# A change to a kernel

A Trainium2 kernel in Tile. Each change is traced through the code before it is run; then its result is given, and at the end why.

## The inputs

From the reference program:

~~~python
D_MODEL = 1024
BATCH = 1
SEQ = 512
DEPTH = 2
N_MIXERS = 2
SSM_GROUP = 16
SSM_GROUPS = D_MODEL // SSM_GROUP
SSM_STATE = 64
CONV_WIDTH = 3
FFN_HIDDEN = ((8 * D_MODEL + 3 * 256 - 1) // (3 * 256)) * 256
N_SSM_LAYERS = (DEPTH + 1) // 2
N_CONV_LAYERS = DEPTH // 2
RMS_EPS = 1e-6
DT_MIN = 1e-3
DT_MAX = 1e-1
N_ATTN_LAYERS = (DEPTH + 1) // 2
N_HGRN_LAYERS = DEPTH // 2
ATTN_HEAD_DIM = 64
ATTN_HEADS = D_MODEL // ATTN_HEAD_DIM
DILATED_PATTERNS = ((128, 1), (512, 4), (2048, 16))
N_GROUPS = len(DILATED_PATTERNS)
ROPE_THETA = 10000.0
HGRN_EXPAND = 128
HGRN_HEADS = D_MODEL // HGRN_EXPAND
HGRN_DK = HGRN_EXPAND
HGRN_DV = D_MODEL // HGRN_HEADS
HGRN_CHUNK = 64
D_FF = 4 * D_MODEL
LN_EPS = 1e-5
DEEPNORM_ALPHA = (2 * DEPTH) ** 0.25
DEEPNORM_BETA = (8 * DEPTH) ** -0.25
F32 = jnp.float32
_drawn_inputs = setup_inputs
def setup_inputs(seed=0):
    out = dict(first_inputs(seed))
    for name, value in second_inputs(seed + 1).items():
        if name != "x":
            out[name + "_2"] = value
    return out
def setup_inputs(seed=0):
    import zlib
    import numpy as np
    out = dict(_drawn_inputs(seed))
    spreads = {}
    factors = {'norm1_g': 4.498,
     'norm2_g': 6.319,
     'b_ada': 2.91,
     'ssm_a_re': 64.0,
     'ssm_a_im': 47.384,
     'ssm_log_step': 55.64,
     'ssm_b_re': 64.0,
     'ssm_b_im': 64.0,
     'ssm_c_re': 64.0,
     'ssm_c_im': 64.0,
     'final_g': 2.819,
     'hgrn_norm_g_2': 24.077,
     'lb_logits_2': 8.0}
    for name, (base, spread) in spreads.items():
        noise = np.random.default_rng([zlib.crc32(name.encode()), seed]).standard_normal(out[name].shape)
        drawn = base * np.exp(spread * noise) if base else spread * noise
        out[name] = __import__('jax').numpy.asarray(drawn.astype(out[name].dtype))
    for name, factor in factors.items():
        out[name] = (out[name] * factor).astype(out[name].dtype)
    return out
~~~

## The kernel

This version passes the check below. Parts that the changes do not touch are left out, as marked.

~~~python
# ... lines 1 to 4 stand in the diff
from concourse import mybir
from concourse._compat import with_exitstack
F32 = mybir.dt.float32
R32 = mybir.dt.float32r
I32 = mybir.dt.int32
AF = mybir.ActivationFunctionType
OP = mybir.AluOpType
PSUM = bass.MemoryType.PSUM
S = 512
D = 1024
KT = 8
RMS_EPS = 1e-6
LN_EPS = 1e-5
MAGIC = 12582912.0
def dap(t, off, pat):
    return bass.AP(tensor=t.tensor, offset=t.offset + off, ap=pat)
def make_consts():
    import numpy as np
    f = np.float32
    ident = np.eye(128, dtype=f)
    p = np.arange(128)
    one = np.ones((128, 1), f)
    ct = {
        "ident": ident,
        "sw": np.roll(ident, 64, axis=1),
        "sws": np.roll(ident, 64, axis=1) * np.where(p < 64, -1.0, 1.0).astype(f)[:, None],
        "sg": np.where(p < 64, -1.0, 1.0).astype(f)[:, None],
        "gs": np.where(p < 64, 1.0, -1.0).astype(f)[:, None],
        "hpi": one * f(math.pi / 2),
        "cm": one * (np.arange(64) != 0).astype(f)[None],
        "ci": one * np.arange(64, dtype=f)[None],
# ... lines 36 to 44 left out
    ct["m1"] = np.concatenate([prev, cur], 1)
    ct["m23"] = np.concatenate([cur, p3], 1)
# ... lines 47 to 51 left out
    ct["rst"] = one * (np.arange(512) % 64 != 0).astype(f)[None]
    offs, cols, o = {}, [], 0
    for k, v in ct.items():
        offs[k] = (o, v.shape[1])
        cols.append(v)
        o += v.shape[1]
    return np.ascontiguousarray(np.concatenate(cols, 1).astype(f)), offs
def make_rope():
    import numpy as np
# ... lines 61 to 63 left out
    ang = np.arange(S, dtype=f)[None, :] * inv[:, None]
# ... lines 65 to 69 left out
ROPE_ARR = make_rope()
VROWS0 = [("c", 8), ("norm1_g", 16), ("b_ada", 96)]
VROWS1 = [("norm2_g", 16), ("final_g", 8), ("conv_w", 24), ("hgrn_norm_g_2", 8), ("lb_logits_2", 16)]
VROWS2 = [("ln_mix_g_2", 16), ("ln_mix_b_2", 16), ("ln_ffn_g_2", 16), ("ln_ffn_b_2", 16)]
@with_exitstack
def body(ctx, tc, a, out, dbg=None, stop=None):
    nc = tc.nc
    V, A, P, T = nc.vector, nc.scalar, nc.gpsimd, nc.tensor
    const = ctx.enter_context(tc.tile_pool(name="const", bufs=1))
    act_p = ctx.enter_context(tc.tile_pool(name="act", bufs=1))
    raw_p = ctx.enter_context(tc.tile_pool(name="raw", bufs=3))
# ... lines 81 to 83 left out
    def psum(**cfg):
        es = stack()
        pool = es.enter_context(tc.tile_pool(name="ps_" + "_".join(cfg), bufs=1, space=PSUM, reuse_waits="tile"))
        for k, v in cfg.items():
            pools[k] = (pool, v)
        return es
    def pst(tag, shape=(128, 512)):
        pool, n = pools[tag]
        return pool.tile(list(shape), F32, name="ps_" + tag, tag="ps_" + tag, bufs=n)
    cmap = {}
    def load_consts(pool, first, last, eng=nc.scalar, **kw):
        o0 = CONST_OFF[first][0]
        o1 = sum(CONST_OFF[last])
# ... lines 97 to 101 left out
    def C(n):
        return cmap[n]
    xT = act_p.tile([128, KT, S], F32, name="xT")
    hhi = hlo = None
# ... lines 106 to 120 left out
    for i, nm in enumerate(("ssm_a_re", "ssm_a_im")):
# ... lines 122 to 130 left out
    for i, nm in enumerate(("ssm_b_re", "ssm_b_im")):
# ... lines 132 to 134 left out
        for nm, r in rows:
            eng.dma_start(rt[o:o + r, :], dap(a[nm], 0, [[128, r], [1, 128]]))
            o += r
    def rows_to_cols(rt, rows, i, tag="t"):
        n = sum(r for _, r in rows)
        pt = pst(tag)
# ... lines 141 to 144 left out
        for nm, r in rows:
# ... lines 146 to 148 left out
    for i, nm in enumerate(("ssm_c_re", "ssm_c_im")):
        nc.gpsimd.dma_start(crow[:, :, i, :], dap(a[nm], 0, [[64, 128], [64 * 128, 8], [1, 64]]))
    nc.gpsimd.dma_start(drow, dap(a["ssm_d"], 0, [[0, 128], [16, 64], [1, 16]]))
    ident = C("ident")
# ... lines 153 to 157 left out
    def load_x():
        for i, xt in enumerate(xtok):
            for j in range(2):
                pt = pst("x" if j else "t")
# ... lines 162 to 164 left out
    def load_raw(W, k0, nk, c0, ncol, M):
        raw = raw_p.tile([128, nk, ncol], F32, name="raw", tag="raw")
        nc.sync.dma_start(raw, dap(W, k0 * 128 * M + c0, [[M, 128], [128 * M, nk], [1, ncol]]))
        return raw
    mods = const.tile([128, 2, 48], F32, name="mods")
    def ada_pe(layer, m0, m1):
        for b in range(m0 // 2, m1 // 2):
            raw = raw_p.tile([128, 8, 256], F32, name="raw", tag="raw")
# ... lines 173 to 178 left out
            pt = pst("x")
# ... lines 180 to 185 left out
        for _ in range(n):
            if fillers:
                fillers.pop(0)()
    def ada_dve(layer, m0, m1):
        def one(b):
            def go():
                raw = raw_p.tile([128, 8, 256], F32, name="raw", tag="raw")
                nc.sync.dma_start(raw, dap(a["w_ada"], layer * D * 6 * D + b * 256, [[6 * D, 128], [128 * 6 * D, 8], [1, 256]]))
                acc = tm.tile([128, 256], F32, name="ada_acc", tag="ada_acc")
                V.tensor_scalar(acc, raw[:, 0, :], c_act[:, 0:1], None, op0=OP.mult)
                for k in range(1, 8):
                    V.scalar_tensor_tensor(acc, raw[:, k, :], c_act[:, k:k + 1], acc, op0=OP.mult, op1=OP.add)
                pt = pst("st")
                for s in range(2):
                    T.matmul(pt[:, s:s + 1], acc[:, s * 128:(s + 1) * 128], ones[:, 0:1], start=True, stop=True)
                o = layer * 48 + 2 * b
                V.tensor_tensor(mods[:, layer, 2 * b:2 * b + 2], pt[:, 0:2], VC["b_ada"][:, o:o + 2], op=OP.add)
            return go
        fillers.extend(one(b) for b in range(m0 // 2, m1 // 2))
# ... lines 205 to 211 left out
    def rstd_bc(ssum, ts, eps, inv=None, tag="st"):
        t0, n = ts
        nt = n // 128
        pt = pst(tag)
# ... lines 216 to 224 left out
        V.tensor_tensor(t, r, r, op=OP.mult)
        V.scalar_tensor_tensor(t, t, -0.5, v, op0=OP.mult, op1=OP.mult)
        V.scalar_tensor_tensor(r, t, 1.5, r, op0=OP.add, op1=OP.mult)
# ... lines 228 to 231 left out
    def accum_sq(ssum, m, ts, src):
        t0, n = ts
        dst = ssum[:, t0:t0 + n]
# ... lines 235 to 240 left out
    def split(hi, lo, src):
        A.copy(hi, src)
        V.tensor_tensor(lo, src, hi.bitcast(F32), op=OP.subtract)
# ... lines 244 to 248 left out
    def s5():
        rows_to_cols(vrow0, VROWS0, 0)
        A.activation(c_act, VC["c"], AF.Silu)
        def tiny(nm, n=64, pool=p1):
            return pool.tile([128, n], F32, name=nm)
        pt = pst("t")
# ... lines 255 to 300 left out
        A.activation(cs, ab, AF.Sin, scale=-1.0, bias=C("hpi"))
# ... lines 302 to 339 left out
        def swap(dst, src, eng=V):
# ... lines 341 to 368 left out
        V.tensor_scalar(th8, th, 8.0, None, op0=OP.mult)
# ... lines 370 to 409 left out
        def out_tables(f):
            g = slice(8 * f, 8 * f + 8)
            ft = pp.tile([128, 8, 8, 16], F32, name="ft", bufs=2)
            for i in range(2):
# ... lines 414 to 417 left out
                P.tensor_tensor(ft2, c2[:, gs, None, :].to_broadcast([128, 4, 8, 16]), bc(pim_, slice(1, 9), gs), op=OP.mult)
# ... lines 419 to 427 left out
        ssum = p1.tile([128, S], F32, name="w1t", tag="w1t", bufs=1)
        for k in range(KT):
            accum_sq(ssum, k, (0, S), xT[:, k, :])
        rb = rstd_bc(ssum, (0, S), RMS_EPS, tag="t")
        rbs = pp.tile([128, S], F32, name="rbs")
        A.copy(rbs, rb)
        ph1.close()
        psB.close()
        psC = psum(sD=1, sE=1, sF=1)
        hp_ = ctx.enter_context(tc.tile_pool(name="hh", bufs=1, side="right", reuse_waits="tile"))
        nonlocal hhi, hlo
        hhi = hp_.tile([128, KT, S], R32, name="hhi")
        hlo = hp_.tile([128, KT, S], R32, name="hlo")
        ps2 = pre.enter_context(tc.tile_pool(name="pre2", bufs=2, reuse_waits="tile"))
        def fg(x):
            return x.rearrange("p g c -> p (g c)")
        def rot(dst, src, sr, cr, op):
            rb_ = ps2.tile([128, 8, 64], F32, name="rb", bufs=1)
            tt(rb_, src, sr)
            q = pst("sB", (128, 8, 64))
            T.matmul(fg(q), C("sws"), fg(rb_), start=True, stop=True)
            tt(dst, src, cr)
            tt(dst, dst, q, op)
        def slab(f):
            g = slice(8 * f, 8 * f + 8)
# ... lines 453 to 455 left out
            A.activation(hf, hf, AF.Identity, bias=mod(0, 0)[:, f:f + 1])
            hc = ps2.tile([64, 8, 8, 16], F32, name="hc", bufs=1)
            for j in range(2):
                p = pst("sF" if j else "sA", (64, 4, 8, 16))
                for i in range(4):
                    T.transpose(p[:, i].rearrange("p g h -> p (g h)"), h[:, :, 7 - (4 * j + i)], ident)
                A.copy(hc[:, :, 4 * j:4 * j + 4, :].rearrange("p g l h -> p l g h"), p)
            ang, rn = (ps2.tile([128, 8, 64], F32, name=nm, bufs=1) for nm in ("ang", "rn"))
            sr, cr = (ps2.tile([128, 8, 64], F32, name=nm) for nm in ("sr", "cr"))
            tt(ang, w8[:, g][:, :, None].to_broadcast([128, 8, 64]), C("ci")[:, None, :].to_broadcast([128, 8, 64]))
            V.tensor_scalar(rn, ang, MAGIC, None, op0=OP.add)
            V.scalar_tensor_tensor(ang, rn, -MAGIC, ang, op0=OP.add, op1=OP.subtract)
            A.activation(sr, ang, AF.Sin, scale=-6.2831845)
            A.activation(rn, ang, AF.Abs)
            A.activation(cr, rn, AF.Sin, scale=-6.2831845, bias=C("hpi"))
            d0 = ps2.tile([128, 8, 64], F32, name="d0", bufs=1)
            P.tensor_tensor(d0, r8[:, g][:, :, None].to_broadcast([128, 8, 64]),
                            C("cm")[:, None, :].to_broadcast([128, 8, 64]), op=OP.mult)
            p = pst("sE", (128, 8, 64))
            for i in range(8):
                T.transpose(p[:, i, :], hc[:, i].rearrange("p l h -> p (l h)"), ident[0:64, 0:64])
            U = ps2.tile([128, 8, 64], F32, name="U", bufs=3)
            A.copy(U, p)
            yield
            p = pst("sB", (128, 8, 64))
# ... lines 481 to 489 left out
            ft = Ft[f]
            Y = ps2.tile([64, 8, 8, 16], F32, name="Y", bufs=1)
            for j in range(2):
                p = pst("sC", (64, 4, 8, 16))
                for i in range(4):
                    gi = 4 * j + i
                    T.matmul(p[:, i], U[:, gi, :], TT[:, :, 8 * f + gi, :], start=True, stop=False)
                    T.matmul(p[:, i], sp[:, gi, 0:64], ft[:, gi], start=False, stop=True)
                A.copy(Y[:, :, 4 * j:4 * j + 4, :].rearrange("p l g h -> p g l h"), p)
            p = pst("sD", (128, 8, 64))
            for l in range(8):
                T.transpose(p[:, l, :], Y[:, l].rearrange("p g h -> p (g h)"), ident[0:64, 0:64])
            y = ps2.tile([128, S], F32, name="y", bufs=1)
            A.activation(y.rearrange("p (c l) -> p l c", l=8), p, AF.Gelu_apprx_tanh)
            split(hhi[:, f, :], hlo[:, f, :], y)
            if f + 2 < 8:
                out_tables(f + 2)
            if stop == "s5":
                nc.sync.dma_start(dbg[:, f, :], y)
            yield
        pipeline([slab(f) for f in range(8)], 3)
        return psC
    psC = s5()
    psC.close()
# ... lines 514 to 520 stand in the diff
    if stop == "s5":
        return
    sm = ctx.enter_context(tc.tile_pool(name="sm", bufs=2, reuse_waits="tile"))
    wsp = ctx.enter_context(tc.tile_pool(name="wsp", bufs=3, reuse_waits="tile"))
    mixs = stack()
# ... lines 526 to 534 stand in the diff
        for k in range(0, nk, st):
            sl = slice(k, min(nk, k + st))
# ... lines 537 to 542 stand in the diff
        ps = pst("mm")
        cs = slice(sub * 128, sub * 128 + 128)
        for k in range(nk):
            h, l = xh[:, kx + k, t0:t0 + n], xl[:, kx + k, t0:t0 + n]
            T.matmul(ps[:, 0:n], hi[:, k, cs], h, start=(k == 0), stop=False)
            T.matmul(ps[:, 0:n], hi[:, k, cs], l, start=False, stop=False)
            T.matmul(ps[:, 0:n], lo[:, k, cs], h, start=False, stop=(k == nk - 1))
        return ps[:, 0:n]
    def run(blocks, xh, xl, kx, nk, k0=0, first=0, halves=HALF):
        if first:
            ld = [load(W, M, k0, nk, c0) for W, M, c0, _ in blocks[:first]]
            for ts in halves:
                for (W, M, c0, cb), w in zip(blocks[:first], ld):
                    for s in range(2):
                        cb(s, mm(w, s, xh, xl, kx, nk, ts), ts)
        for W, M, c0, cb in blocks[first:]:
            w = load(W, M, k0, nk, c0)
            pump()
            for s in range(2):
                cb(s, mm(w, s, xh, xl, kx, nk, FULL[0]), FULL[0])
    def chunks(nkt):
        sizes = [6] * ((nkt - 4) // 6)
        while sum(sizes) < nkt:
            sizes.append(4)
        assert sum(sizes) == nkt
        return [(sum(sizes[:i]), n) for i, n in enumerate(sizes)]
    def out_gemm(W, off, src, nkt, upd, done, feed=None):
        ch = chunks(nkt)
        W = dap(W, off, [[1, 1]])
        nch = len(ch)
        def part(c):
            k0, nk = ch[c]
            xh, xl, kx = src(c)
            last = c == nch - 1
            if not last:
                for b in range(4):
                    w = load(W, D, k0, nk, b * 256)
                    for s in range(2):
                        upd(2 * b + s, mm(w, s, xh, xl, kx, nk, FULL[0]), FULL[0], c, last)
            else:
                ld = [load(W, D, k0, nk, b * 512, 512) for b in range(2)]
                for ts in HALF:
                    for m in range(8):
                        upd(m, mm(ld[m // 4], m % 4, xh, xl, kx, nk, ts), ts, c, last)
                    done(ts)
        return ch, part
    def upd_gate(gcol, ssum):
        def upd(m, ps, ts, c, last):
            t0, n = ts
            x = xT[:, m, t0:t0 + n]
            V.scalar_tensor_tensor(x, ps, gcol[:, m:m + 1], x, op0=OP.mult, op1=OP.add)
            if last:
                accum_sq(ssum, m, ts, x)
        return upd
    def rms_to_h(gcol, shcol, ssum, ts, eps=RMS_EPS):
        t0, n = ts
        sl = slice(t0, t0 + n)
        rb = rstd_bc(ssum, ts, eps)
        for k in range(KT):
            t = sm.tile([128, n], F32, name="nt", tag="nt")
            V.scalar_tensor_tensor(t, xT[:, k, sl], gcol[:, k:k + 1], rb, op0=OP.mult, op1=OP.mult)
            A.activation(hhi[:, k, sl], t, AF.Identity, bias=shcol[:, k:k + 1])
            V.scalar_tensor_tensor(hlo[:, k, sl], t, shcol[:, k:k + 1], hhi[:, k, sl].bitcast(F32),
                                   op0=OP.add, op1=OP.subtract)
    def dump(nm):
        if stop == nm:
# ... lines 609 to 611 left out
    def ffn(w_in, w_in_off, w_out, w_out_off, F, gated, upd, done):
        Min = 2 * F if gated else F
        Wi = dap(w_in, w_in_off, [[1, 1]])
        hid = {}
        ch, part = out_gemm(w_out, w_out_off, lambda c: (hid[c][0], hid[c][1], 0), F // 128, upd, done)
        def up(c, first):
            k0, nk = ch[c]
            hi = hid_p.tile([128, 6, S], R32, name="hidh", tag="hidh")
            lo = hid_p.tile([128, 6, S], R32, name="hidl", tag="hidl")
            hid[c] = (hi, lo)
            blocks = []
            b = 0
            while b < nk:
                nb = min(2, nk - b)
                if gated:
# ... lines 627 to 631 left out
                    def cb_u(s, ps, ts, sil=sil, b=b):
                        sl = slice(ts[0], ts[0] + ts[1])
                        t = sil.pop((s, ts))
                        V.tensor_tensor(t, t, ps, op=OP.mult)
                        split(hi[:, b + s, sl], lo[:, b + s, sl], t)
                    blocks.append(((k0 + b) * 128, nb, cb_g))
                    blocks.append((F + (k0 + b) * 128, nb, cb_u))
                else:
                    def cb(s, ps, ts, b=b):
                        sl = slice(ts[0], ts[0] + ts[1])
# ... lines 642 to 648 left out
            ld = [load(Wi, Min, 0, 8, c0, nb * 128) for c0, nb, _ in blocks[:nf]]
# ... lines 650 to 677 left out
    def mix_add(m, ts, t):
        t0, n = ts
# ... lines 680 to 709 left out
    hid_p = tm = main.enter_context(tc.tile_pool(name="hid", bufs=2, reuse_waits="tile"))
    for ts in HALF:
# ... lines 712 to 722 left out
    def conv_blocks(Wc):
        st = {}
        def cb_c(s, ps, ts):
            t = tm.tile([128, ts[1]], F32, name="silu", tag="silu", bufs=4)
            A.copy(t, ps)
            st["c", s, ts] = t
        def mk_v(b):
            def cb_v(s, ps, ts):
                if (b, s) not in st:
                    cv = cv_p.tile([128, 2 + S], F32, name="cv", bufs=3)
                    V.memset(cv[:, 0:2], 0.0)
                    st[b, s] = cv
                V.tensor_tensor(st[b, s][:, 2 + ts[0]:2 + ts[0] + ts[1]], st.pop(("c", s, ts)), ps, op=OP.mult)
            return cb_v
        def mk_b(b):
            def cb_b(s, ps, ts):
                m = 2 * b + s
                if m % 4 == 0:
                    hid[m // 4] = tuple(hid_p.tile([128, 6, S], R32, name=n, tag=n) for n in ("hidh", "hidl"))
                hi, lo = hid[m // 4]
                cv = st.pop((b, s))
                t = cv_p.tile([128, S], F32, name="cvt")
                A.activation(t, cv[:, 2:2 + S], AF.Identity, scale=cw[:, 16 + m:17 + m])
                V.scalar_tensor_tensor(t, cv[:, 1:1 + S], cw[:, 8 + m:9 + m], t, op0=OP.mult, op1=OP.add)
                V.scalar_tensor_tensor(t, cv[:, 0:S], cw[:, m:m + 1], t, op0=OP.mult, op1=OP.add)
                V.tensor_tensor(t, t, ps, op=OP.mult)
                split(hi[:, m % 4, :], lo[:, m % 4, :], t)
            return cb_b
        bl = []
        for b in range(4):
            bl += [(Wc, 3 * D, D + b * 256, cb_c), (Wc, 3 * D, 2 * D + b * 256, mk_v(b)), (Wc, 3 * D, b * 256, mk_b(b))]
        return bl
    run(conv_blocks(dap(a["conv_w_in"], 0, [[1, 1]])), hhi, hlo, 0, 8, first=2)
    pump(len(fillers))
    ch, part = out_gemm(a["conv_w_out"], 0, lambda c: (hid[c][0], hid[c][1], 0), 8, upd_gate(mod(1, 2), ss2),
                        lambda ts: rms_to_h(gain[1, 4], mod(1, 3), ss2, ts))
    for c in range(2):
        part(c)
# ... lines 761 to 763 left out
    def final_rms(ts):
        t0, n = ts
        sl = slice(t0, t0 + n)
        rb = rstd_bc(ss3, ts, RMS_EPS)
        for k in range(KT):
            V.scalar_tensor_tensor(xT[:, k, sl], xT[:, k, sl], VC["final_g"][:, k:k + 1], rb, op0=OP.mult, op1=OP.mult)
            split(hhi[:, k, sl], hlo[:, k, sl], xT[:, k, sl])
    ffn(a["w_ffn_in"], D * 2 * FH, a["w_ffn_out"], FH * D, FH, True, upd_gate(mod(1, 5), ss3), final_rms)
    main.close()
# ... lines 773 to 775 left out
    def upd_deep(zsum, ncall):
        cnt = {}
        def upd(m, ps, ts, c, last):
            t0, n = ts
            sl = slice(t0, t0 + n)
            x = xT[:, m, sl]
# ... lines 782 to 785 left out
            if last:
                if m == 0:
                    V.tensor_copy(zsum[:, sl], x)
                else:
                    V.tensor_tensor(zsum[:, sl], zsum[:, sl], x, op=OP.add)
        return upd
    def layer_norm(gcol, bcol, zsum, ssq, ts, to_h=True):
        t0, n = ts
        sl = slice(t0, t0 + n)
        nt = n // 128
        pt = pst("st")
        for j in range(nt):
            T.matmul(pt[:, j:j + 1], zsum[:, t0 + j * 128:t0 + (j + 1) * 128], inv_d, start=True, stop=True)
        mu = sm.tile([128, 4], F32, name="ln_mu", tag="ln_mu")
        V.tensor_copy(mu[:, 0:nt], pt[:, 0:nt])
        mb = pst("st")
        for j in range(nt):
            T.matmul(mb[:, j * 128:(j + 1) * 128], mu[:, j:j + 1].to_broadcast([128, 128]), ident, start=True, stop=True)
        for k in range(KT):
            V.tensor_tensor(xT[:, k, sl], xT[:, k, sl], mb[:, 0:n], op=OP.subtract)
            accum_sq(ssq, k, ts, xT[:, k, sl])
        rb = rstd_bc(ssq, ts, LN_EPS)
        for k in range(KT):
            x = xT[:, k, sl]
            V.scalar_tensor_tensor(x, x, gcol[:, k:k + 1], rb, op0=OP.mult, op1=OP.mult)
            if to_h:
                A.activation(hhi[:, k, sl], x, AF.Identity, bias=bcol[:, k:k + 1])
                V.scalar_tensor_tensor(hlo[:, k, sl], x, bcol[:, k:k + 1], hhi[:, k, sl].bitcast(F32),
                                       op0=OP.add, op1=OP.subtract)
# ... lines 815 to 820 stand in the diff
    rope = ap_.tile([128, 2, S], F32, name="rope", bufs=1)
    nc.scalar.dma_start(rope, a["rope"])
    DA = 3 * 3 * D
    Wa = dap(a["attn_w_in_2"], 0, [[1, 1]])
    zs, zq = new_ssum(), new_ssum()
    upd_a = upd_deep(zs, 4)
# ... lines 827 to 944 stand in the diff
            V.tensor_tensor(e2, mst2[:, :, :, 0], mx, op=OP.subtract)
            A.activation(e1, e1, AF.Exp, scale=0.125)
            A.activation(e2, e2, AF.Exp, scale=0.125)
            V.tensor_tensor(z, e1, pm[:, :, :, 1], op=OP.mult)
            V.tensor_tensor(f2, e2, mst2[:, :, :, 1], op=OP.mult)
            V.tensor_tensor(z, z, f2, op=OP.add)
# ... lines 951 to 959 stand in the diff
            f1 = sm8("jf1")
            V.tensor_copy(f1, pf)
# ... lines 962 to 996 stand in the diff
    m2 = stack()
    hid_p = tm = m2.enter_context(tc.tile_pool(name="hid2", bufs=2, reuse_waits="tile"))
    FF = a["ffn_w_up_2"].shape[2]
    zs, zq = new_ssum(), new_ssum()
    ffn(a["ffn_w_up_2"], 0, a["ffn_w_down_2"], 0, FF, False, upd_deep(zs, 0),
        lambda ts, zs=zs, zq=zq: layer_norm(vcol("ln_ffn_g_2", 0), vcol("ln_ffn_b_2", 0), zs, zq, ts))
    if dump("ffnb0"):
        return
    m2.close()
    hg = stack()
    hp = hg.enter_context(tc.tile_pool(name="hg", bufs=2, reuse_waits="tile"))
    hid_p = hg.enter_context(tc.tile_pool(name="hid3", bufs=1, reuse_waits="tile"))
    Wh = dap(a["hgrn_w_in_2"], 0, [[1, 1]])
    lbc = const.tile([128, 8], F32, name="lbc")
    olb = const.tile([128, 8], F32, name="olb")
    lt = VC["lb_logits_2"]
    lm = hp.tile([128, 8], F32, name="lm", bufs=1)
    le = hp.tile([128, 2, 8], F32, name="le", bufs=1)
    V.tensor_tensor(lm, lt[:, 0:8], lt[:, 8:16], op=OP.max)
    for i in range(2):
        V.tensor_tensor(le[:, i], lt[:, 8 * i:8 * i + 8], lm, op=OP.subtract)
    A.activation(le, le, AF.Exp)
    V.tensor_tensor(lm, le[:, 0], le[:, 1], op=OP.add)
    V.reciprocal(lm, lm)
    V.tensor_tensor(lbc, le[:, 1], lm, op=OP.mult)
    V.tensor_tensor(olb, le[:, 0], lm, op=OP.mult)
    inv_k = const.tile([128, 1], F32, name="inv_k")
    V.memset(inv_k, 1.0 / 128)
    aT = []
    for i in range(2):
        t = hp.tile([128, 4, 128], F32, name=f"aT{i}", bufs=1)
        P.memset(t, 0.0)
        aT.append(t)
    load_consts(hp, "tri", "rst", bufs=1)
    tri = C("tri").bitcast(I32)
    rst = C("rst")
    hid = {}
    psG.close()
    psG = psum(mm=3, ka=2, ho=1, kv=1, st=1)
    def hgrn_pair(b, first):
        wq = load(Wh, 3 * D, 0, 8, b * 256)
        wf = load(Wh, 3 * D, 0, 8, D + b * 256)
        w2 = lambda nm, **k: hp.tile([128, 2, S], F32, name=nm, **k)
        qs, ke, sg = w2("hq"), w2("hk"), w2("hsg", bufs=1)
        for ts in (HALF if first else FULL):
            sl = slice(ts[0], ts[0] + ts[1])
            for s in range(2):
                A.activation(qs[:, s, sl], mm(wq, s, hhi, hlo, 0, 8, ts), AF.Silu)
            for s in range(2):
                ps = mm(wf, s, hhi, hlo, 0, 8, ts)
                A.activation(sg[:, s, sl], ps, AF.Sigmoid)
                A.activation(ke[:, s, sl], ps, AF.Sigmoid, scale=-1.0)
        wv = load(Wh, 3 * D, 0, 8, 2 * D + b * 256)
        v = hp.tile([128, 4, 256], F32, name="hv")
        for t in range(4):
            ps = pst("mm")[:, 0:256]
            for k in range(8):
                h, l = (x[:, k, nat_tile(t)] for x in (hhi, hlo))
# ... lines 1055 to 1057 left out
            A.copy(v[:, t], ps)
        for s in range(2):
            m = 2 * b + s
            if m % 4 == 0:
                hid[m // 4] = tuple(hid_p.tile([128, 4, S], R32, name=n) for n in ("hidh", "hidl"))
            hi, lo = hid[m // 4]
            t = hp.tile([128, S], F32, name="hf")
# ... lines 1065 to 1069 left out
            ex = hp.tile([128, S], F32, name="hx")
            dec = hp.tile([128, 8], F32, name="hdec")
            A.activation(ex, bf, AF.Exp)
            A.activation(dec, bb[:, :, 63], AF.Exp)
            qd = hp.tile([128, S], F32, name="hqd")
            V.tensor_tensor(qd, qs[:, s], ex, op=OP.mult)
            ex2 = hp.tile([128, S], F32, name="hx")
            A.activation(ex2, bf, AF.Exp, scale=-1.0)
            V.tensor_scalar(ke[:, s], ke[:, s], olb[:, m:m + 1], None, op0=OP.mult)
            kd = hp.tile([128, S], F32, name="hkd", bufs=1)
            V.tensor_tensor(kd, ke[:, s], ex2, op=OP.mult)
            ex3 = hp.tile([128, 8, 64], F32, name="hx")
            V.tensor_tensor(ex3, bb[:, :, 63:64].to_broadcast([128, 8, 64]), bb, op=OP.subtract)
            A.activation(ex3, ex3, AF.Exp)
            kk = ex3.rearrange("p c i -> p (c i)")
            V.tensor_tensor(kk, kk, ke[:, s], op=OP.mult)
            kps = pst("ka", (128, 4, 128))
            for t_ in range(4):
                T.transpose(kps[:, t_], kk[:, nat_tile(t_)], ident)
            kt = hp.tile([128, 4, 128], F32, name="hkt", bufs=1)
            A.copy(kt, kps)
            aps = pst("ka", (128, 4, 128))
# ... lines 1092 to 1097 left out
            st = None
            for c in range(8):
                t_, hf = c // 2, c % 2
                rows = slice(64 * hf, 64 * hf + 64)
# ... lines 1102 to 1105 left out
                if c < 7:
# ... lines 1107 to 1113 left out
                    st = ns
# ... lines 1115 to 1122 left out
    ch, part = out_gemm(a["hgrn_w_out_2"], 0, lambda c: (hid[c][0], hid[c][1], 0), 8, upd_deep(zs2, 0),
# ... lines 1124 to 1129 left out
    psG = psum(mm=5, st=3)
# ... lines 1131 to 1135 left out
    hid_p = tm = m3.enter_context(tc.tile_pool(name="hid4", bufs=2, reuse_waits="tile"))
# ... lines 1137 to 1155 left out
def kernel(**inputs):
# ... lines 1157 to 1161 left out
    for name in _INS:
        v = _np.ascontiguousarray(inputs[name])
        arrays[f"in_{name}_dram"] = v
        args[name] = nc.dram_tensor(f"in_{name}_dram", v.shape, mybir.dt.from_np(v.dtype), kind="ExternalInput").ap()
    arrays["in_consts_dram"] = CONST_ARR
    args["consts"] = nc.dram_tensor("in_consts_dram", CONST_ARR.shape, F32, kind="ExternalInput").ap()
    arrays["in_rope_dram"] = ROPE_ARR
    args["rope"] = nc.dram_tensor("in_rope_dram", ROPE_ARR.shape, F32, kind="ExternalInput").ap()
# ... lines 1170 to 1174 left out
~~~

## The check

Each version is built for the chip and then run in the instruction-level simulator with its race detector on. The run must end, and the outputs must be finite and agree with the reference within bounds. A version can fail by a data race, a semaphore race, a deadlock, NaN or inf, wrong values, a read of memory that it has not written, or a refusal by the build. The simulator fills memory that was never written with NaN and refuses most reads of bytes that still belong to an earlier tile. Tile gives a tile its slot at its first write; tiles of one tag take their slots in the order in which the code first writes them, while other ready work may be reordered; a deadlock over slots is found when the kernel is built.

## Change 1, to the kernel above

~~~diff
--- before.py
+++ after.py
@@ -1,4 +1,5 @@
 import math
+from collections import defaultdict
 from contextlib import ExitStack
 import concourse.bass as bass
 import concourse.tile as tile
@@ -514,7 +515,7 @@
     psA.close()
     psG = psum(mm=5, st=3)
     for i, rows in enumerate((VROWS1, VROWS2)):
-        rt = const.tile([128, 128], F32, name="vrow")
+        rt = raw_p.tile([128, 8, 256], F32, name="raw", tag="raw")[:, 0, 0:128]
         load_rows(rt, rows, nc.gpsimd)
         rows_to_cols(rt, rows, i + 1, "st")
     pre.close()
@@ -526,9 +527,7 @@
     tm = mixs.enter_context(tc.tile_pool(name="mixp", bufs=2, reuse_waits="tile"))
     FULL = [(0, S)]
     HALF = [(0, 256), (256, 256)]
-    def load(W, M, k0, nk, c0, ncol=256):
-        raw = raw_p.tile([128, nk, ncol], F32, name="raw", tag="raw")
-        nc.sync.dma_start(raw, dap(W, k0 * 128 * M + c0, [[M, 128], [128 * M, nk], [1, ncol]]))
+    def split_w(raw, nk, ncol):
         hi = wsp.tile([128, nk, ncol], R32, name="whi", tag="whi")
         lo = wsp.tile([128, nk, ncol], R32, name="wlo", tag="wlo")
         st = max(1, min(nk, 1024 // ncol))
@@ -537,6 +536,8 @@
             A.copy(hi[:, sl], raw[:, sl])
             V.tensor_tensor(lo[:, sl], raw[:, sl], hi[:, sl].bitcast(F32), op=OP.subtract)
         return hi, lo
+    def load(W, M, k0, nk, c0, ncol=256):
+        return split_w(load_raw(W, k0, nk, c0, ncol, M), nk, ncol)
     def mm(w, sub, xh, xl, kx, nk, ts):
         hi, lo = w
         t0, n = ts
@@ -815,6 +816,7 @@
             A.activation(x, x, AF.Identity, bias=bcol[:, k:k + 1])
     def vcol(nm, layer):
         return VC[nm][:, 8 * layer:8 * layer + 8]
+    QCB = 1
     at = stack()
     ap_ = at.enter_context(tc.tile_pool(name="at", bufs=2, reuse_waits="tile"))
     load_consts(ap_, "m1", "selB", bufs=1)
@@ -827,118 +829,144 @@
     Wao = dap(a["attn_w_out_2"], 0, [[1, 1]])
     def nat_tile(tt_):
         return slice(tt_ * 128, tt_ * 128 + 128)
-    def v_proj(g, b4):
-        w = load(Wa, DA, 0, 8, (3 * g + 2) * D + b4 * 256)
-        v = ap_.tile([128, 4, 256], F32, name="v", bufs=3)
-        for t in range(4):
-            ps = pst("mm")[:, 0:256]
-            for k in range(8):
-                if g == 0:
-                    h, l = (x[:, k, nat_tile(t)] for x in (hhi, hlo))
-                else:
-                    h, l = (x[:, k, :].rearrange("p (j r) -> p r j", r=4)[:, t, :] for x in (hhi, hlo))
-                T.matmul(ps, h, w[0][:, k], start=(k == 0), stop=False)
-                T.matmul(ps, h, w[1][:, k], start=False, stop=False)
-                T.matmul(ps, l, w[0][:, k], start=False, stop=(k == 7))
-            A.copy(v[:, t], ps)
-        return v
-    def qk_proj(g, i, b4):
-        w = load(Wa, DA, 0, 8, (3 * g + i) * D + b4 * 256)
-        res = []
-        for s in range(2):
-            ps = mm(w, s, hhi, hlo, 0, 8, FULL[0])
-            qc = ap_.tile([128, S], F32, name="qc")
-            A.copy(qc, ps)
-            sw = ap_.tile([128, S], F32, name="qsw")
+    def nat(x, t):
+        return x[:, nat_tile(t)]
+    def cls(x, t):
+        return x.rearrange("p (j r) -> p r j", r=4)[:, t, :]
+    vv, qk = {}, {}
+    def v_items(g, b4):
+        box = {}
+        def one(t):
+            def go():
+                if t == 0:
+                    box["w"] = load(Wa, DA, 0, 8, (3 * g + 2) * D + b4 * 256)
+                    vv[g] = ap_.tile([128, 4, 256], F32, name="v", bufs=3)
+                hi, lo = box["w"]
+                ps = pst("mm")[:, 0:256]
+                for k in range(8):
+                    h, l = ((nat if g == 0 else cls)(x[:, k, :], t) for x in (hhi, hlo))
+                    T.matmul(ps, h, hi[:, k], start=(k == 0), stop=False)
+                    T.matmul(ps, h, lo[:, k], start=False, stop=False)
+                    T.matmul(ps, l, hi[:, k], start=False, stop=(k == 7))
+                A.copy(vv[g][:, t], ps)
+            return go
+        return [one(t) for t in range(4)]
+    def qk_load(g, pr):
+        raw = raw_p.tile([128, 8, 256], F32, name="raw", tag="raw")
+        for i in range(2):
+            nc.sync.dma_start(raw[:, :, 128 * i:128 * i + 128],
+                              dap(a["attn_w_in_2"], (3 * g + i) * D + pr * 128, [[DA, 128], [128 * DA, 8], [1, 128]]))
+        return split_w(raw, 8, 256)
+    def qk_items(g, pr):
+        box = {}
+        def part(i, w, ts):
+            if "qc" not in box:
+                box["qc"] = ap_.tile([128, 2, S], F32, name="qc", bufs=QCB)
+                box["sw"] = ap_.tile([128, 2, S], F32, name="qsw", bufs=1)
+            if i not in box:
+                box[i] = qk[g, pr, i] = ap_.tile([128, S], F32, name="qk", bufs=12)
+            qc, sw = box["qc"], box["sw"]
+            t0, n = ts
+            sl = slice(t0, t0 + n)
+            ps = mm(w, i, hhi, hlo, 0, 8, ts)
+            A.copy(qc[:, i, sl], ps)
             for q in range(4):
-                nc.gpsimd.dma_start(sw[32 * q:32 * q + 32], qc[32 * (q ^ 1):32 * (q ^ 1) + 32])
-            t = qc
-            V.tensor_tensor(t, ps, rope[:, 0], op=OP.mult)
-            V.tensor_tensor(sw, sw, rope[:, 1], op=OP.mult)
-            q = ap_.tile([128, S], F32, name="qk", bufs=12)
-            dst = q
+                nc.gpsimd.dma_start(sw[32 * q:32 * q + 32, i, sl], qc[32 * (q ^ 1):32 * (q ^ 1) + 32, i, sl])
+            t, u = qc[:, i, sl], sw[:, i, sl]
+            V.tensor_tensor(t, ps, rope[:, 0, sl], op=OP.mult)
+            V.tensor_tensor(u, u, rope[:, 1, sl], op=OP.mult)
+            dst = box[i][:, sl]
             if g:
-                t, sw = (x.rearrange("p (j r) -> p r j", r=4) for x in (t, sw))
-                dst = q.rearrange("p (r j) -> p r j", r=4)
-            V.tensor_tensor(dst, t, sw, op=OP.add)
-            res.append(q)
-        return res
-    def attn_batch(b4):
-        qk = {}
-        vv = {}
-        for g in range(3):
-            for i in range(2):
-                qk[g, i] = qk_proj(g, i, b4)
-            vv[g] = v_proj(g, b4)
-        ohi = ap_.tile([128, 2, S], R32, name="ohi", bufs=1)
-        olo = ap_.tile([128, 2, S], R32, name="olo", bufs=1)
-        for pr in range(2):
-            q1, k1, q2, k2, q3, k3 = (qk[g, i][pr] for g in range(3) for i in range(2))
-            mst = ap_.tile([128, 4, 2, 2], F32, name="mst")
-            mst2 = ap_.tile([128, 4, 2, 2], F32, name="mst2")
-            pvs = []
-            for hh in range(2):
+                t, u = (x.rearrange("p (j r) -> p r j", r=4) for x in (t, u))
+                dst = box[i].rearrange("p (r j) -> p r j", r=4)[:, :, t0 // 4:(t0 + n) // 4]
+            V.tensor_tensor(dst, t, u, op=OP.add)
+        def one(i):
+            def go():
+                if i == 0:
+                    box["w"] = qk_load(g, pr)
+                part(i, box["w"], FULL[0])
+            return go
+        return [one(0), one(1)], part
+    def soft_steps(pr, steps, base):
+        b = {}
+        hc0 = 128 * (pr % 2)
+        def scores(hh, u):
+            def go():
+                if "mst" not in b:
+                    b["mst"] = ap_.tile([128, 4, 2, 2], F32, name="mst")
+                    b["mst2"] = ap_.tile([128, 4, 2, 2], F32, name="mst2")
+                q1, k1, q2, k2, q3, k3 = (qk[g, pr, i] for g in range(3) for i in range(2))
                 rows = slice(64 * hh, 64 * hh + 64)
-                pv = pst("pv", (128, 8, 64))
-                for u in range(4):
-                    sc = pst("sc", (128, 2, 256))
-                    for s in range(2):
-                        t = (2 * u + s) % 4
-                        if u < 2:
-                            if t:
-                                T.matmul(sc[:, s], q1[rows, nat_tile(t)], k1[rows, (t - 1) * 128:(t + 1) * 128],
-                                         start=True, stop=True)
-                            else:
-                                T.matmul(sc[:, s, 128:256], q1[rows, nat_tile(t)], k1[rows, nat_tile(t)],
-                                         start=True, stop=True)
+                sc = pst("sc", (128, 2, 256))
+                p = ap_.tile([128, 2, 256], F32, name="p", tag="p", bufs=3)
+                stt = b["mst"] if u < 2 else b["mst2"]
+                nm = ap_.tile([128, 2], F32, name="nm", bufs=4)
+                for s in range(2):
+                    t = (2 * u + s) % 4
+                    if u < 2:
+                        if t:
+                            T.matmul(sc[:, s], q1[rows, nat_tile(t)], k1[rows, (t - 1) * 128:(t + 1) * 128],
+                                     start=True, stop=True)
                         else:
-                            T.matmul(sc[:, s, 0:128], q2[rows, nat_tile(t)], k2[rows, nat_tile(t)],
+                            T.matmul(sc[:, s, 128:256], q1[rows, nat_tile(t)], k1[rows, nat_tile(t)],
                                      start=True, stop=True)
-                            T.matmul(sc[:, s, 128:256], q3[rows, nat_tile(t)], k3[rows, nat_tile(t)],
-                                     start=True, stop=True)
-                    p = ap_.tile([128, 2, 256], F32, name="p", tag="p", bufs=2)
-                    stt = mst if u < 2 else mst2
-                    nm = ap_.tile([128, 2], F32, name="nm", bufs=4)
-                    for s in range(2):
-                        t = (2 * u + s) % 4
-                        c0 = 128 if (u < 2 and t == 0) else 0
-                        msk = C("m1") if u < 2 else C("m23")
-                        V.tensor_tensor_reduce(p[:, s, c0:256], sc[:, s, c0:256], msk[:, c0:256], 1.0, -3e38,
-                                               OP.add, OP.max, accum_out=stt[:, t, hh, 0:1])
-                        V.tensor_scalar(nm[:, s:s + 1], stt[:, t, hh, 0:1], -0.125, None, op0=OP.mult)
-                        A.activation(p[:, s, c0:256], p[:, s, c0:256], AF.Exp, scale=0.125, bias=nm[:, s:s + 1],
-                                     accum_out=stt[:, t, hh, 1:2])
-                    pt_ps = pst("pt", (128, 4, 128))
-                    pt = ap_.tile([128, 4, 128], F32, name="pt", bufs=2)
-                    for s in range(2):
-                        t = (2 * u + s) % 4
-                        for kk in range(2):
-                            if u < 2 and t == 0 and kk == 0:
-                                continue
-                            T.transpose(pt_ps[:, 2 * s + kk], p[:, s, kk * 128:kk * 128 + 128], ident)
-                    lo_ = 1 if u == 0 else 0
-                    if u % 2:
-                        A.copy(pt[:, lo_:4], pt_ps[:, lo_:4])
                     else:
-                        V.tensor_copy(pt[:, lo_:4], pt_ps[:, lo_:4])
-                    for s in range(2):
-                        t = (2 * u + s) % 4
-                        hc = slice((2 * pr + hh) * 64, (2 * pr + hh) * 64 + 64)
-                        o = pv[:, (0 if u < 2 else 4) + t]
-                        if u < 2:
-                            if t:
-                                T.matmul(o, pt[:, 2 * s], vv[0][:, t - 1, hc], start=True, stop=False)
-                            T.matmul(o, pt[:, 2 * s + 1], vv[0][:, t, hc], start=(t == 0), stop=True)
-                        else:
-                            T.matmul(o, pt[:, 2 * s], vv[1][:, t, hc], start=True, stop=False)
-                            T.matmul(o, pt[:, 2 * s + 1], vv[2][:, t, hc], start=False, stop=True)
-                pvs.append(pv)
+                        T.matmul(sc[:, s, 0:128], q2[rows, nat_tile(t)], k2[rows, nat_tile(t)],
+                                 start=True, stop=True)
+                        T.matmul(sc[:, s, 128:256], q3[rows, nat_tile(t)], k3[rows, nat_tile(t)],
+                                 start=True, stop=True)
+                for s in range(2):
+                    t = (2 * u + s) % 4
+                    c0 = 128 if (u < 2 and t == 0) else 0
+                    msk = C("m1") if u < 2 else C("m23")
+                    V.tensor_tensor_reduce(p[:, s, c0:256], sc[:, s, c0:256], msk[:, c0:256], 1.0, -3e38,
+                                           OP.add, OP.max, accum_out=stt[:, t, hh, 0:1])
+                    V.tensor_scalar(nm[:, s:s + 1], stt[:, t, hh, 0:1], -0.125, None, op0=OP.mult)
+                    A.activation(p[:, s, c0:256], p[:, s, c0:256], AF.Exp, scale=0.125, bias=nm[:, s:s + 1],
+                                 accum_out=stt[:, t, hh, 1:2])
+                b["p", hh, u] = p
+            return go
+        def transp(hh, u):
+            def go():
+                p = b.pop(("p", hh, u))
+                pt_ps = pst("pt", (128, 4, 128))
+                pt = ap_.tile([128, 4, 128], F32, name="pt", bufs=2)
+                for s in range(2):
+                    t = (2 * u + s) % 4
+                    for kk in range(2):
+                        if u < 2 and t == 0 and kk == 0:
+                            continue
+                        T.transpose(pt_ps[:, 2 * s + kk], p[:, s, kk * 128:kk * 128 + 128], ident)
+                lo_ = 1 if u == 0 else 0
+                A.copy(pt[:, lo_:4], pt_ps[:, lo_:4])
+                b["pt", hh, u] = pt
+            return go
+        def pvals(hh, u):
+            def go():
+                if u == 0:
+                    b["pv", hh] = pst("pv", (128, 8, 64))
+                pt, pv = b.pop(("pt", hh, u)), b["pv", hh]
+                for s in range(2):
+                    t = (2 * u + s) % 4
+                    hc = slice(hc0 + hh * 64, hc0 + hh * 64 + 64)
+                    o = pv[:, (0 if u < 2 else 4) + t]
+                    if u < 2:
+                        if t:
+                            T.matmul(o, pt[:, 2 * s], vv[0][:, t - 1, hc], start=True, stop=False)
+                        T.matmul(o, pt[:, 2 * s + 1], vv[0][:, t, hc], start=(t == 0), stop=True)
+                    else:
+                        T.matmul(o, pt[:, 2 * s], vv[1][:, t, hc], start=True, stop=False)
+                        T.matmul(o, pt[:, 2 * s + 1], vv[2][:, t, hc], start=False, stop=True)
+            return go
+        def sm8(nm_):
+            return ap_.tile([128, 4, 2], F32, name=nm_, bufs=1)
+        def joint1():
+            mst, mst2 = b["mst"], b["mst2"]
             pm = pst("ox", (128, 4, 2, 2))
             for r in range(4):
                 for qb in range(4):
                     T.matmul(pm[32 * qb:32 * qb + 32, r], C("selA")[:, 32 * r:32 * r + 32],
                              mst[:, qb], start=True, stop=True, tile_position=(0, 32 * qb))
-            sm8 = lambda nm_: ap_.tile([128, 4, 2], F32, name=nm_)
             mx, e1, e2, z, f2 = (sm8(n_) for n_ in ("jm", "je1", "je2", "jz", "jf2"))
             V.tensor_tensor(mx, mst2[:, :, :, 0], pm[:, :, :, 0], op=OP.max)
             V.tensor_tensor(e1, pm[:, :, :, 0], mx, op=OP.subtract)
@@ -951,9 +979,12 @@
             V.reciprocal(z, z)
             V.tensor_tensor(e1, e1, z, op=OP.mult)
             V.tensor_tensor(f2, e2, z, op=OP.mult)
-            fm = ap_.tile([128, 4, 4, 2], F32, name="fm")
+            fm = ap_.tile([128, 4, 4, 2], F32, name="fm", bufs=1)
             V.tensor_tensor(fm, e1[:, :, None, :].to_broadcast([128, 4, 4, 2]),
                             C("qbm")[:, None, :, None].to_broadcast([128, 4, 4, 2]), op=OP.mult)
+            b["fm"], b["f2"] = fm, f2
+        def joint2():
+            fm, f2 = b["fm"], b["f2"]
             pf = pst("ox", (128, 4, 2))
             for r in range(4):
                 T.matmul(pf, C("selB")[:, 128 * r:128 * r + 128], fm[:, r], start=(r == 0), stop=(r == 3))
@@ -962,35 +993,88 @@
             os1 = ap_.tile([128, 4, 2, 64], F32, name="os1", bufs=1)
             os2 = ap_.tile([128, 4, 2, 64], F32, name="os2", bufs=1)
             for hh in range(2):
-                V.tensor_tensor(os1[:, :, hh], pvs[hh][:, 0:4], f1[:, :, hh, None].to_broadcast([128, 4, 64]), op=OP.mult)
-                V.tensor_tensor(os2[:, :, hh], pvs[hh][:, 4:8], f2[:, :, hh, None].to_broadcast([128, 4, 64]), op=OP.mult)
+                pv = b["pv", hh]
+                V.tensor_tensor(os1[:, :, hh], pv[:, 0:4], f1[:, :, hh, None].to_broadcast([128, 4, 64]), op=OP.mult)
+                V.tensor_tensor(os2[:, :, hh], pv[:, 4:8], f2[:, :, hh, None].to_broadcast([128, 4, 64]), op=OP.mult)
+            b["os"] = os1, os2
+        def joint3():
+            os1, os2 = b["os"]
+            if pr % 2 == 0:
+                att["o"] = tuple(ap_.tile([128, 2, S], R32, name=n_, bufs=1) for n_ in ("ohi", "olo"))
+            ohi, olo = att["o"]
             t1, t2 = pst("ox", (128, 4, 128)), pst("ox", (128, 4, 128))
             for t in range(4):
                 T.transpose(t1[:, t], os1[:, t].rearrange("p h e -> p (h e)"), ident)
+            for t in range(4):
                 T.transpose(t2[:, t], os2[:, t].rearrange("p h e -> p (h e)"), ident)
-            o = ap_.tile([128, S], F32, name="p", tag="p", bufs=2)
+            o = os1.rearrange("p q h e -> p (q h e)")
             A.copy(o, t1.rearrange("p q t -> p (q t)"))
             V.tensor_tensor(o.rearrange("p (j r) -> p r j", r=4), o.rearrange("p (j r) -> p r j", r=4), t2, op=OP.add)
-            split(ohi[:, pr], olo[:, pr], o)
-        last = b4 == 3
-        if not last:
-            for b in range(4):
-                w = load(Wao, D, 2 * b4, 2, b * 256)
-                for s in range(2):
-                    upd_a(2 * b + s, mm(w, s, ohi, olo, 0, 2, FULL[0]), FULL[0], b4, False)
+            split(ohi[:, pr % 2], olo[:, pr % 2], o)
+        units = [(hh, u) for hh in range(2) for u in range(4)]
+        for i, (hh, u) in enumerate(units):
+            steps[base + i].append((0, scores(hh, u)))
+            steps[base + i + LT].append((1, transp(hh, u)))
+            steps[base + i + LP].append((2, pvals(hh, u)))
+        steps[base + 8].append((3, joint1))
+        steps[base + 7 + LP].append((4, joint2))
+        steps[base + 8 + LP].append((5, joint3))
+    att = {}
+    def out_items(b4):
+        box = {}
+        def one(m):
+            def go():
+                if m % 4 == 0:
+                    box["w"] = load(Wao, D, 2 * b4, 2, (m // 4) * 512, 512)
+                ohi, olo = att["o"]
+                upd_a(m, mm(box["w"], m % 4, ohi, olo, 0, 2, FULL[0]), FULL[0], b4, False)
+            return go
+        return [one(m) for m in range(8)]
+    LT, LP = 2, 3
+    NP = 8
+    psG.close()
+    psG = psum(mm=2, sc=2, pt=1, pv=2, ox=1)
+    its = [qk_items(g, 0) for g in range(3)]
+    ld = [qk_load(g, 0) for g in range(2)]
+    for ts in HALF:
+        for g in range(2):
+            for i in range(2):
+                its[g][1](i, ld[g], ts)
+    for f in its[2][0] + v_items(0, 0) + v_items(1, 0) + v_items(2, 0):
+        f()
+    steps = defaultdict(list)
+    for p in range(NP):
+        base = 8 * p
+        soft_steps(p, steps, base)
+        if p + 1 < NP:
+            q = [f for g in range(3) for f in qk_items(g, p + 1)[0]]
+            if p % 2 == 0:
+                if p:
+                    v = [v_items(g, p // 2) for g in range(3)]
+                    for st_, fs in ((-1, v[0][0:2]), (0, v[0][2:] + v[1][0:1]), (1, v[1][1:4]), (2, v[2][0:3]),
+                                    (3, v[2][3:] + q[0:1]), (4, q[1:2]), (5, q[2:4]), (6, q[4:6]),
+                                    (7, out_items(p // 2 - 1))):
+                        steps[base + st_].extend((-1, f) for f in fs)
+                else:
+                    for i, f in enumerate(q):
+                        steps[base + i + 1].append((-1, f))
+            else:
+                for i, f in enumerate(q):
+                    steps[base + i + 1].append((-1, f))
         else:
-            ld = [load(Wao, D, 2 * b4, 2, b * 512, 512) for b in range(2)]
-            nonlocal psG
-            psG.close()
-            psG = psum(mm=5, st=3)
-            for ts in HALF:
-                for m in range(8):
-                    upd_a(m, mm(ld[m // 4], m % 4, ohi, olo, 0, 2, ts), ts, b4, True)
-                layer_norm(vcol("ln_mix_g_2", 0), vcol("ln_mix_b_2", 0), zs, zq, ts)
+            for i, f in enumerate(out_items(NP // 2 - 2)):
+                steps[base + i].append((-1, f))
+    for st_ in range(max(steps) + 1):
+        for _, f in sorted(steps[st_], key=lambda x: x[0]):
+            f()
+    ld = [load(Wao, D, D // 128 - 2, 2, b * 512, 512) for b in range(2)]
+    ohi, olo = att["o"]
     psG.close()
-    psG = psum(mm=3, sc=2, pt=1, pv=1, ox=1)
-    for b4 in range(4):
-        attn_batch(b4)
+    psG = psum(mm=5, st=3)
+    for ts in HALF:
+        for m in range(8):
+            upd_a(m, mm(ld[m // 4], m % 4, ohi, olo, 0, 2, ts), ts, 3, True)
+        layer_norm(vcol("ln_mix_g_2", 0), vcol("ln_mix_b_2", 0), zs, zq, ts)
     at.close()
     if dump("mixb0"):
         return
~~~

### Trace

1. The hunks in order.
 - Adds the import of `defaultdict`.
 - `vrow` moves from `const` to a slice of a `raw` tile.
 - `load` is split into `load_raw` and `split_w`, with the same tags `raw`, `whi` and `wlo`.
 - `QCB = 1` is added.
 - `v_proj`, `qk_proj` and `attn_batch` become closures: `v_items` (tag `v`, 3 slots, dict `vv`), `qk_items` (`qc`, `qsw`, `qk` with 12 slots), `soft_steps`, and `out_items` (`att["o"]`).
 - `fm` and the `j*` tiles get one slot, and `p` gets three.
 - `joint1`/`joint2`/`joint3` take over the tail of each pair.
 - PSUM becomes mm=2, sc=2, pt=1, pv=2, ox=1. A table `steps` now orders the work.

2. Small hunks. `rt = raw_p.tile([128, 8, 256], ...)[:, 0, 0:128]` is a 128x128 view, the shape `load_rows` had before, filled by DMA and then turned by `rows_to_cols`. Rows used are 72 and 64. The inner code of `rows_to_cols` is left out. `load_raw(W, k0, nk, c0, ncol, M)` has the argument order that `load` passes, and issues the same DMA as the removed lines. These hunks keep their meaning.

3. PSUM count. 2+2+1+2+1 = 8 banks; `pv` is 8*64*4 = 2048 bytes, one bank, and so are `sc` and `pt`. This fits the 8 banks of 2 KiB that the Trainium skill's PSUM page gives.

4. SBUF. `qc` and `qsw` go from 2x2048 to 1x4096 bytes each, so no change. `p` gains 2048 bytes, while `vrow`, `fm` and the small tiles shrink. Growth is small and the total cannot be formed from the printed lines.

5. Do slots rotate without a cycle? With LT=2, at step i+2 the scores of unit i+2 come before the transposes of unit i, so three `p` tiles are live with three slots. SBUF `pt` is made at i+2 and read at i+3, after the next one is made: two live, two slots. `pv` of pair p is read last in `joint2` at base+10, and the next pair's first `pv` is written at base+11. `t1` and `t2` share one `ox` slot: all writes of `t1` now precede those of `t2`, and the copy that frees `t1` needs nothing of `t2`. No cycle here.

6. `qk`: pair 0 takes six tiles, pair 1 six more at steps 1 to 6. Pair 2's first is made at step 9 (p=1, base 8, `steps[base + i + 1]`), while pair 0's last scores ran at step 7. Twelve slots suffice.

7. Which `vv` does a late `pvals` read? The lookup `vv[0][:, t - 1, hc]` happens when the closure runs, not when it is made. Pair p's units 0..7 run `pvals` at `steps[base + i + LP]`, LP=3, so steps base+3 to base+10. The last three fall in the next pair's window. Pair 1 has base 8: unit 4 (hh=1, u=0) at 15, unit 5 (u=1) at 16, unit 6 (u=2) at 17, unit 7 (u=3) at 18.

8. When is `vv` replaced? For p=2, base=16, the table puts `v[0][0:2]` at 15, `v[0][2:] + v[1][0:1]` at 16, `v[1][1:4]` at 17, `v[2][0:3]` at 18, and `v[2][3:] + q[0:1]` at 19. All have key -1, and `sorted(..., key=lambda x: x[0])` places them ahead of `pvals`, key 2. The item for t=0 executes `vv[g] = ap_.tile(...)`.

9. Step 15: `vv[0]` already names batch 1's tile when pair 1, of batch 0, runs unit 4. It reads t=0 and t=1, both just written, with batch 1's values. `hc0` is 128, a right column range of the wrong batch. That is a finite wrong product. Step 16 reads t-1=1, 2 and 3, all written, again of batch 1. Step 17 reads new `vv[1]` at t=0,1 (written) with old `vv[2]`.

10. Step 18, unit 7, hh=1, u=3: `t = (2 * u + s) % 4` gives 2 and 3. Before it, `v[2][0:3]` has made the new `vv[2]` and written t=0,1,2. The item for t=3 sits at step 19. So `T.matmul(o, pt[:, 2 * s + 1], vv[2][:, t, hc], ...)` with s=1 reads `vv[2][:, 3, 128+64:128+128]` of a tile whose fourth block no instruction has written.

11. Could a dependency make that read wait for the t=3 write? The write `A.copy(vv[g][:, t], ps)` for t=3 is traced later than the read, so it is a write after a read: it waits for the matmul, not the reverse. Tag `v` has three slots and was filled in order g=0,1,2 by batch 0; the new `vv[2]` is the sixth tile and takes a slot an old `v` tile held. Block 3 therefore still holds that earlier tile's bytes. The simulator refuses such a read.

12. Output items. For even p the tuple `(7, out_items(p // 2 - 1))` gives batches 0, 1, 2 at p=2, 4, 6. For p=7 the else branch adds `out_items(NP // 2 - 2)`, again batch 2, at steps 56 to 63. Batch 2 is added twice. Further, pair 6's `joint3` at 48+11=59 makes new `ohi`/`olo` and fills only index 0; items m=4..7 at 60..63 read `mm(..., ohi, olo, 0, 2, ...)`, index 1 included, which pair 7 writes only at 67. This is the same kind of early read, much later in the run.

13. Rope order: `qc` is copied, the four DMAs read it, then `V.tensor_tensor(t, ps, ...)` overwrites it. Tile orders this write after those reads. For half 0 the destination columns are `[:, :, 0:64]`, and 256/4=64 matches the source view. This part closes.

14. Weighing. The wrong-batch products at step 15 come earlier but are finite and would show only in a final comparison. The read at step 18 is present on every schedule, since its write is traced after it, and it stops the run on the spot. No build cycle was found. The forecast is a refused read of `vv[2][:, 3]`, whose block still holds another tile's data.

Verdict before the run: it reads memory that it has not written, or goes out of bounds (chance of passing: 2 in 100).

### Result

The version deadlocked.

~~~text
DeadlockException: Deadlock detected!
Tile whi_9645 (needed by I-9647, InstTensorCopy from kernel.py::536) is waiting for a slot of tag 'whi' (without tag= or offset=, a tile's tag is its name) of pool 'wsp' (bufs=3); all of that tag's slots are held by whi_9277, whi_9286, whi_9567.
Tile raw_9995 (needed by I-9996, InstDMACopy from kernel.py::857) is waiting for a slot of tag 'raw' (without tag= or offset=, a tile's tag is its name) of pool 'raw' (bufs=3); all of that tag's slots are held by raw_9643, raw_9756, raw_9869.
Tile qc_9362 (needed by I-9390, InstTensorCopy from kernel.py::872) is waiting for a slot of tag 'qc' (without tag= or offset=, a tile's tag is its name) of pool 'at' (bufs=1); all of that tag's slots are held by qc_9292.
Tile ps_mm_9432 (needed by I-9433, InstMatmult from kernel.py::548) is waiting for a slot of tag 'ps_mm' (without tag= or offset=, a tile's tag is its name) of pool 'ps_mm_sc_pt_pv_ox' (bufs=2); all of that tag's slots are held by ps_mm_9365, ps_mm_9399.
If the tiles on a line above must be live at the same time, raise bufs= for their tag or give some of them another tag.
  line 1255, in kernel: with tile.TileContext(nc) as tc:
~~~

## Trying a fix

The opening loop runs `HALF` outside `g`, while `part` makes one `qc` and one `qsw` per group and keeps both for both halves. With `QCB = 1`, group 1's `qc_9362` needs the slot of `qc_9292`, which group 0 still needs for half 1. Group 1's two projections hold `ps_mm_9365` and `ps_mm_9399`, so group 0's next, `ps_mm_9432`, gets no bank: a cycle. The `whi` and `raw` lines are loads queued behind it. Scratch must end with its half; keying both tiles by `ts` does that without more SBUF, whereas a second `qc` slot alone leaves `qsw` stuck. Two further faults are mended: trace steps 7 to 11, where `vv` needs the batch in its key, and step 12, where the final `else` repeats `out_items(2)`, already placed at step 55.

~~~diff
--- before.py
+++ after.py
@@ -841,5 +841,5 @@
                 if t == 0:
                     box["w"] = load(Wa, DA, 0, 8, (3 * g + 2) * D + b4 * 256)
-                    vv[g] = ap_.tile([128, 4, 256], F32, name="v", bufs=3)
+                    vv[g, b4] = ap_.tile([128, 4, 256], F32, name="v", bufs=3)
                 hi, lo = box["w"]
                 ps = pst("mm")[:, 0:256]
@@ -849,5 +849,5 @@
                     T.matmul(ps, h, lo[:, k], start=False, stop=False)
                     T.matmul(ps, l, hi[:, k], start=False, stop=(k == 7))
-                A.copy(vv[g][:, t], ps)
+                A.copy(vv[g, b4][:, t], ps)
             return go
         return [one(t) for t in range(4)]
@@ -861,10 +861,10 @@
         box = {}
         def part(i, w, ts):
-            if "qc" not in box:
-                box["qc"] = ap_.tile([128, 2, S], F32, name="qc", bufs=QCB)
-                box["sw"] = ap_.tile([128, 2, S], F32, name="qsw", bufs=1)
+            if ("qc", ts) not in box:
+                box["qc", ts] = ap_.tile([128, 2, S], F32, name="qc", bufs=QCB)
+                box["sw", ts] = ap_.tile([128, 2, S], F32, name="qsw", bufs=1)
             if i not in box:
                 box[i] = qk[g, pr, i] = ap_.tile([128, S], F32, name="qk", bufs=12)
-            qc, sw = box["qc"], box["sw"]
+            qc, sw = box["qc", ts], box["sw", ts]
             t0, n = ts
             sl = slice(t0, t0 + n)
@@ -953,9 +953,9 @@
                     if u < 2:
                         if t:
-                            T.matmul(o, pt[:, 2 * s], vv[0][:, t - 1, hc], start=True, stop=False)
-                        T.matmul(o, pt[:, 2 * s + 1], vv[0][:, t, hc], start=(t == 0), stop=True)
+                            T.matmul(o, pt[:, 2 * s], vv[0, pr // 2][:, t - 1, hc], start=True, stop=False)
+                        T.matmul(o, pt[:, 2 * s + 1], vv[0, pr // 2][:, t, hc], start=(t == 0), stop=True)
                     else:
-                        T.matmul(o, pt[:, 2 * s], vv[1][:, t, hc], start=True, stop=False)
-                        T.matmul(o, pt[:, 2 * s + 1], vv[2][:, t, hc], start=False, stop=True)
+                        T.matmul(o, pt[:, 2 * s], vv[1, pr // 2][:, t, hc], start=True, stop=False)
+                        T.matmul(o, pt[:, 2 * s + 1], vv[2, pr // 2][:, t, hc], start=False, stop=True)
             return go
         def sm8(nm_):
@@ -1062,7 +1062,4 @@
                 for i, f in enumerate(q):
                     steps[base + i + 1].append((-1, f))
-        else:
-            for i, f in enumerate(out_items(NP // 2 - 2)):
-                steps[base + i].append((-1, f))
     for st_ in range(max(steps) + 1):
         for _, f in sorted(steps[st_], key=lambda x: x[0]):
~~~

Each `qc` and `qsw` tile now has its last use before the next one's first write, so one slot rotates. The batch key makes new `v` tiles wait for old readers: at step 15 two projections may hold both `mm` banks, but the old reads up to step 18 need no `mm` tile, so no cycle follows. Each batch is added once. What remains open is the SBUF total, the left-out lines of `upd_deep`, and the DMA order in the build. Chance of passing: 77 in 100.

The patched version passed the check.

The run confirms that the patched version builds and passes the check; it was not run on a chip. The `ts` keys cure the deadlock for the check and leave `qc` and `qsw` one slot each. Given up is the `out_items` work beside the last pair; dropping batch 2's items at step 55 and moving those of the `else` ahead of step 59 was another place to mend. The `vv` key and the removed `else` were not tested alone.

## Why change 1 failed

A tag's slots are given in the order of first writes and freed only after the last use, as the check's text says for the order and the message for the held slots. With one slot, the next tile's first write waits for the last use of the tile that holds it. When that last use in turn waits for something held behind that first write, as group 0's half 1 waits here for an `mm` bank that group 1 holds, nothing can move. Before the change, `qk_proj` made `qc` and `qsw` afresh for each product, under the pool's `bufs=2`, and finished with them before it made the next.

Two more rules apply. A closure that looks up `vv[0]` reads the binding of the moment it runs; before the change `attn_batch` made its own `vv` and used it up before the next batch. And each partial product must be added once: `attn_batch` ran the output products once for each `b4`.

On a chip. The build stops while the instructions are being ordered, so no program exists and nothing reaches a chip.

The trace in hindsight. Step 4 reached `qc` and `qsw` but counted only bytes, "so no change", although one slot had replaced two. Step 5 asked about slot cycles for `p`, `pt`, `pv` and `ox`, then closed with "No cycle here" without visiting `qc`, `qsw` or `mm`. Step 13 followed one box through the rope lines and never interleaved two. Step 14's "No build cycle was found" rested on that gap, and its forecast of a refused read fell with it. Writing out the opening loop as g=0, g=1, g=0, g=1 against `if "qc" not in box` and `bufs=QCB` shows two live tiles on one slot, with `mm=2` filled by g=1.

The findings of steps 7 to 12 stand in the code, but the build stopped before any run could show them. The patched version mends them together with the deadlock, so its pass does not show what each would have done alone.

To carry over. When a change makes a tile once per closure and a loop interleaves several closures, count the tiles of that tag live between first and last use against its `bufs`, and follow the PSUM slots held by whoever waits. A count above `bufs` is not yet a deadlock: in the patched version a fourth `v` tile is first written in the code before the last read of the first, on three slots, and it builds, because that read needs nothing that the waiting work holds. Equal bytes in fewer slots is not an equal pool.
